# A change to a kernel

A Trainium2 kernel in raw Bass. Each change is traced through the code before it is run; then its result is given, and at the end why.

## The inputs

From the reference program:

~~~python
D_MODEL = 1024
BATCH = 1
SEQ = 256
DEPTH = 2
CHUNK = 64
N_A = DEPTH // 2
N_B = DEPTH - N_A
N_DENSE = (DEPTH + 1) // 2
N_MOE = DEPTH // 2
CONV_WIDTH = 31
HEAD_DIM = 64
N_HEADS = D_MODEL // HEAD_DIM
N_KV_HEADS = 4
GROUP = N_HEADS // N_KV_HEADS
WINDOW_CHUNKS = 2
NUM_BUCKETS = 32
MAX_DISTANCE = 128
D_FF = 2816
N_EXPERTS = 8
TOP_K = 2
D_FF_EXPERT = 3584
EPS = 1e-6
kernel_name = "yoco_conformer_swa_sink_moe"
_drawn_inputs = setup_inputs
def setup_inputs(seed: int = 0) -> dict:
    key = jax.random.key(seed)
    ks = jax.random.split(key, 32)
    f32 = jnp.float32
    def nrm(k, shape, fan_in):
        return jax.random.normal(k, shape, f32) * (fan_in ** -0.5)
    def gain(k, shape):
        return jnp.ones(shape, f32) + 0.01 * jax.random.normal(k, shape, f32)
    def small(k, shape, scale=0.01):
        return scale * jax.random.normal(k, shape, f32)
    D = D_MODEL
    return {
        "x": jax.random.normal(ks[0], (BATCH, SEQ, D), f32),
        "norm_mix_g": gain(ks[1], (DEPTH, D)),
        "norm_ffn_g": gain(ks[2], (DEPTH, D)),
        "conv_pw1_w": nrm(ks[3], (N_A, D, 2 * D), D),
        "conv_pw1_b": small(ks[4], (N_A, 2 * D)),
        "conv_dw_w": nrm(ks[5], (N_A, CONV_WIDTH, D), CONV_WIDTH),
        "conv_dw_b": small(ks[6], (N_A, D)),
        "conv_ln_g": gain(ks[7], (N_A, D)),
        "conv_ln_b": small(ks[8], (N_A, D)),
        "conv_pw2_w": nrm(ks[9], (N_A, D, D), D),
        "conv_pw2_b": small(ks[10], (N_A, D)),
        "kv_norm_g": gain(ks[11], (D,)),
        "w_k": nrm(ks[12], (D, N_KV_HEADS * HEAD_DIM), D),
        "w_v": nrm(ks[13], (D, N_KV_HEADS * HEAD_DIM), D),
        "w_q": nrm(ks[14], (N_B, D, N_HEADS * HEAD_DIM), D),
        "attn_sinks": small(ks[15], (N_B, N_HEADS), 0.5),
        "w_o": nrm(ks[16], (N_B, N_HEADS * HEAD_DIM, D), N_HEADS * HEAD_DIM),
        "rel_bias": small(ks[17], (NUM_BUCKETS, N_HEADS), 0.5),
        "ffd_w_gate": nrm(ks[18], (N_DENSE, D, D_FF), D),
        "ffd_w_up": nrm(ks[19], (N_DENSE, D, D_FF), D),
        "ffd_w_down": nrm(ks[20], (N_DENSE, D_FF, D), D_FF),
        "moe_router_w": nrm(ks[21], (N_MOE, D, N_EXPERTS), D),
        "moe_router_b": small(ks[22], (N_MOE, N_EXPERTS)),
        "moe_w_gate": nrm(ks[23], (N_MOE, N_EXPERTS, D, D_FF_EXPERT), D),
        "moe_w_up": nrm(ks[24], (N_MOE, N_EXPERTS, D, D_FF_EXPERT), D),
        "moe_w_down": nrm(ks[25], (N_MOE, N_EXPERTS, D_FF_EXPERT, D), D_FF_EXPERT),
        "final_norm_g": gain(ks[26], (D,)),
    }
def setup_inputs(seed=0):
    import zlib
    import numpy as np
    out = dict(_drawn_inputs(seed))
    spreads = {}
    factors = {'kv_norm_g': 8.0,
     'attn_sinks': 64.0,
     'final_norm_g': 31.468,
     'conv_ln_b': 2.895,
     'moe_router_b': 8.0}
    for name, (base, spread) in spreads.items():
        noise = np.random.default_rng([zlib.crc32(name.encode()), seed]).standard_normal(out[name].shape)
        drawn = base * np.exp(spread * noise) if base else spread * noise
        out[name] = __import__('jax').numpy.asarray(drawn.astype(out[name].dtype))
    for name, factor in factors.items():
        out[name] = (out[name] * factor).astype(out[name].dtype)
    return out
~~~

## The kernel

This version passes the check below. Parts that the changes do not touch are left out, as marked.

~~~python
import math
from contextlib import ExitStack
import numpy as np
import concourse.bass as bass
from concourse import mybir
P = 128
S = 256
D = 1024
TT = S // P
DC = D // P
HALF = 512
CONV = 31
# ... lines 13 to 20 left out
E, F_EXP = 8, 3584
EB = F_EXP // HALF
# ... lines 23 to 34 left out
U_MOE = U_O + O_UNITS
PASS_UNITS = 6 * EB
PASS_HALVES = 2 * PASS_UNITS
MAX_PASSES = 11
# ... lines 39 to 46 left out
I32 = mybir.dt.int32
# ... lines 48 to 76 left out
def trunk(nc, x, norm_mix_g, norm_ffn_g, conv_pw1_w, conv_pw1_b, conv_dw_w, conv_dw_b, conv_ln_g,
# ... lines 78 to 81 left out
    with ctx:
        def sb(name, shape, dt=F32):
            return ctx.enter_context(nc.sbuf_tensor(name, shape, dt))
        def sem(name):
            return ctx.enter_context(nc.semaphore(name))
        ring = sb("ring", [P, RING, UNIT])
        wh = sb("wh", [P, SPLITS, HUNIT], F32R)
        wl = sb("wl", [P, SPLITS, HUNIT], F32R)
        both = sb("both", [P, 2 * CHUNK + 2 * DC * S], F32R)
        ath = sb("ath", [P, 4, P], F32R)
        atl = sb("atl", [P, 4, P], F32R)
        hnl = sb("hnl", [P, TT, D], F32R)
        yh = sb("yh", [P, D], F32R)
# ... lines 95 to 101 stand in the diff
        prob = sb("prob", [P, 2, TT, GROUP, BAND])
        bias = sb("bias", [P, 2, TT, GROUP, BAND])
        gB = sb("gB", [P, D])
        rw = sb("rw", [P, DC, E])
        nsinks = sb("nsinks", [P, HEADS])
        X = sb("X", [P, TT, D])
        R1 = sb("R1", [P, 2048])
        R2 = sb("R2", [P, DC * (S + CONV - 1)])
        R3 = sb("R3", [P, 3136])
        ident = sb("ident", [P, P])
        ones = sb("ones", [P, P])
        cv = sb("cv", [P, CV_ROWS])
        sinks = sb("sinks", [P, HEADS])
        rb = sb("rb", [P, E])
        ss = sb("ss", [P, 5, TT])
        ms = sb("ms", [P, 5, TT])
        rstd = sb("rstd", [P, 5, TT])
        mhalf = sb("mhalf", [P, TT])
        eps = sb("eps", [P, 1])
# ... lines 121 to 128 stand in the diff
        upad = R2[:, :].rearrange("p (k s) -> p k s", k=DC)
        sq = R2[:, 0:2048].rearrange("p (k s) -> p k s", k=DC)
        dw = R3[:, 2816:3072].rearrange("p (k w) -> p k w", k=DC)
        rows = R3[:, 0:1024]
        pw2_bias = R3[:, 0:1024]
        cvrows = R3[0:CV_ROWS, 1024:1152]
        sig = R3[:, 1024:1536].rearrange("p (b s) -> p b s", b=2)
        vA = R3[:, 1536:1536 + DVE_CHUNKS * S].rearrange("p (k s) -> p k s", k=DVE_CHUNKS)
# ... lines 137 to 140 left out
        diag = R3[:, 2560:2816].rearrange("p (t c) -> p t c", t=TT)
# ... lines 142 to 148 left out
        fsil = R3[:, 0:1024].rearrange("p (b c) -> p b c", b=2)
        fact = R3[:, 1024:2048].rearrange("p (b j s) -> p b j s", b=2, j=2)
        frest = R2[:, 0:2048].rearrange("p (b a c s) -> p b a c s", b=2, a=2, c=2)
        QT = R2[:, 0:2048].rearrange("p (k s) -> p k s", k=DC)
        KT = R3[:, 0:CHUNK + KV_HEADS * S]
        KTg = KT[:, CHUNK:].rearrange("p (j a s) -> p j a s", j=2, a=2)
        VB = R3[:, 1088:2112].rearrange("p (c d) -> p c d", c=4)
        probT = R1[:, :].rearrange("p (b t h q) -> p b t h q", b=2, t=TT, h=GROUP)
        softm = small[:, 0:192].rearrange("p (g v t h) -> p g v t h", g=KV_HEADS, v=6, t=TT)
        xgh = both[:, 2 * CHUNK + 2 * D:2 * CHUNK + 3 * D].rearrange("p (k s) -> p k s", k=DC)
        xgl = both[:, 2 * CHUNK + 3 * D:2 * CHUNK + 4 * D].rearrange("p (k s) -> p k s", k=DC)
        hn = prob[:, :, :, :, :].rearrange("p b t h k -> p b (t h k)")
# ... lines 161 to 171 stand in the diff
            return col(a).rearrange("p (t e) -> p t e", t=TT)
        logit, best, first, second = by_tile(0), by_tile(16), by_tile(32), by_tile(48)
        bestf, mask, rankm, comb = by_tile(64), by_tile(80), by_tile(96), by_tile(112)
        gap, gexp, g1, g2 = col(128, 2), col(130, 2), col(132, 2), col(134, 2)
        over, cum, wide, extra = col(136, 8), col(144, 8), col(152, 8), col(160, 4)
        tabf = col(200, 36)
        best_i = tab[:, 40:56].bitcast(U32).rearrange("p (t e) -> p t e", t=TT)
# ... lines 179 to 223 left out
        dve = sem("dve_chain")
# ... lines 225 to 243 left out
        hnh_ready = sem("hnh_ready")
        hnl_ready = sem("hnl_ready")
# ... lines 246 to 249 left out
        dgap = sem("gap_ready")
        egap = sem("gap_exp")
        mask_ready = sem("mask_ready")
        rank_done = sem("rank_done")
        table_ready = sem("table_ready")
        slots_ready = sem("slots_ready")
        rows_done = sem("rows_done")
        rows_ready = sem("rows_ready")
# ... lines 258 to 264 stand in the diff
        bias_cut = sem("bias_cut")
        q_high = sem("q_high")
        q_low = sem("q_low")
        q_ready = sem("q_ready")
# ... lines 269 to 277 left out
        place_done = sem("place_done")
        place_ready = sem("place_ready")
# ... lines 280 to 283 left out
        y_high = sem("y_high")
        y_low = sem("y_low")
        o_done = sem("o_done")
        o_added = sem("o_added")
# ... lines 288 to 295 left out
        def product_done(eng, n, later=0):
            if n < U_FFD:
                eng.wait_ge(units_used, n + 1)
            else:
                eng.wait_ge(halves_used, later * PASS_HALVES + half_no(n, 1) + 1)
        dense_at = {u: U_FFD + n for n, u in enumerate(dense_units())}
        expert_at = {u: U_MOE + n for n, u in enumerate(expert_units())}
# ... lines 303 to 324 left out
        def _(sp):
# ... lines 326 to 332 left out
            for t in range(TT):
                sp.dma_start(X[:, t, :], x[0, t * P:(t + 1) * P, :]).then_inc(x_in[t], 16)
# ... lines 335 to 382 left out
            sp.wait_ge(table_ready, 1)
            passes = sp.value_load(tab[0:1, 32:33], min_val=E, max_val=MAX_PASSES)
# ... lines 385 to 390 left out
            for t in range(TT):
                for half in range(2):
                    cols = slice(half * HALF, (half + 1) * HALF)
                    sp.wait_ge(final_ready, 2 * t + half + 1)
                    sp.dma_start(out[0, t * P:(t + 1) * P, cols], X[:, t, cols]).then_inc(stored, 16)
            sp.wait_ge(stored, 16 * 2 * TT)
        @block.gpsimd
        def _(pool):
            pool.memset(ident[:, :], 0.0).then_inc(consts, 1)
            pool.memset(ones[:, :], 1.0 / D).then_inc(consts, 1)
# ... lines 401 to 404 left out
            pool.affine_select(out=ident[:, :], in_=ident[:, :], compare_op=ALU.not_equal, fill=1.0, base=0,
                               pattern=[[-1, P]], channel_multiplier=1).then_inc(consts, 1)
# ... lines 407 to 422 left out
                root(1, t)
            pool.wait_ge(var_done, TT)
            pool.memset(ones[:, :], 1.0).then_inc(consts, 1)
            for t in range(TT):
# ... lines 427 to 432 stand in the diff
                               pattern=[[1, P]], channel_multiplier=-1).then_inc(consts, 1)
            pool.memset(KT[:, 0:CHUNK], 0.0).then_inc(kv_pads, 1)
            pool.memset(VB[0:64, 0, :], 0.0).then_inc(kv_pads, 1)
            pool.wait_ge(bias_out, 16)
            def load_bias(g):
                src = bass.AP(tensor=scratch.tensor, offset=GROUP * g * CHUNK * DELTAS + CHUNK - 1,
# ... lines 439 to 449 left out
            for g in range(KV_HEADS):
                pool.wait_ge(rden_ready, g + 1)
                for t in range(TT):
                    pool.tensor_tensor(prob[:, g % 2, t], prob[:, g % 2, t],
                                       spread(softm[:, g, 5, t, :].rearrange("p (h a) -> p h a", a=1), 2, BAND),
                                       ALU.mult).then_inc(prob_ready, 1)
                if g < 2:
                    pool.wait_ge(biased, 2 * g + 2)
                    load_bias(g + 2)
                    cut_bias(g + 2)
            for t in range(TT):
# ... lines 461 to 466 stand in the diff
        def _(sa):
            vectors = [(CV_MIX0, norm_mix_g.rearrange("l (k p) -> (l k) p", p=P)),
                       (CV_FFN0, norm_ffn_g.rearrange("l (k p) -> (l k) p", p=P)),
                       (CV_KV, kv_norm_g.rearrange("(k p) -> k p", p=P)),
# ... lines 471 to 486 left out
            def norm_out(n, dst, gain):
                for k in (0, 1, 4, 5):
                    sa.wait_ge(xT_done, 4 * n + k // 2 + 1)
                    sa.mul(dst[:, k, :], xT_bank(k), cv[:, gain + k:gain + k + 1]).then_inc(hT_act, 1)
# ... lines 491 to 494 left out
            def make_taps(some):
                for m, (c, w) in some:
                    if m >= DIAGS:
                        sa.wait_ge(tap_used, m - DIAGS + 1)
                    sa.mul(taps[:, m % DIAGS, :], ident[:, :], dw[:, c, w:w + 1]).then_inc(tap_act, 1)
# ... lines 500 to 524 left out
            for t in range(TT):
                for part, (lo, hi) in enumerate(((0, DVE_CHUNKS), (DVE_CHUNKS, DC))):
                    sa.wait_ge(vc_ready, 2 * t + part + 1)
# ... lines 528 to 540 left out
            def high_parts(n, later=0):
                for h in range(2):
# ... lines 543 to 546 left out
                    sa.copy(wh[:, place(n, h), :], ring_half(n, h)).then_inc(wh_ready, 1)
            def norm_high(n, dst, gain):
                for k in range(DC):
                    sa.wait_ge(xT_done, 4 * n + k // 2 + 1)
                    sa.mul(dst[:, k, :], xT_bank(k), cv[:, gain + k:gain + k + 1]).then_inc(h_high, 1)
            def fact_high(i):
# ... lines 553 to 555 left out
                sa.copy(fact_parts(i)[0], fact[:, i % 2]).then_inc(facth_ready, 1)
# ... lines 557 to 560 left out
            for i in range(FB):
# ... lines 562 to 564 left out
                for c in range(2):
                    sa.copy(frest[:, i % 2, 0, c, :], PB[4 + c][:, S:]).then_inc(frest_ready, 1)
# ... lines 567 to 570 left out
                for c in range(2):
                    sa.copy(frest[:, i % 2, 1, c, :], PB[6 + c][:, S:]).then_inc(frest_ready, 1)
# ... lines 573 to 582 left out
            for k in range(DC):
                if k % 2 == 0:
                    sa.wait_ge(h_low, DC + k + 2)
                sa.mul(qh[:, k, :], xT_bank(k), cv[:, CV_MIX1 + k:CV_MIX1 + k + 1]).then_inc(q_high, 1)
# ... lines 587 to 592 left out
            sa.copy(VB[:, 1:4:2, :], PB[1][:, :].rearrange("p (c d) -> p c d", c=2)).then_inc(v_evicted, 1)
            high_parts(U_Q + 1)
            def queries(g):
                product_done(sa, U_Q + g)
                sa.mul(QT[:, 2 * g:2 * g + 2, :], q_bank(g)[:, :], HD ** -0.5).then_inc(q_ready, 1)
# ... lines 598 to 605 left out
            def probs_T(g):
                for t in range(TT):
                    sa.wait_ge(pT_done, TT * g + t + 1)
                    sa.copy(probT[:, g % 2, t], PB[own_bank(g) + t][:, :]).then_inc(pT_act, 1)
# ... lines 610 to 628 left out
            def router_in_T(t):
                sa.wait_ge(hrT_done, t + 1)
                sa.copy(tokens(hrT[:, 0:4, :], t), PB[4 + 2 * t][:, :].rearrange("p (k s) -> p k s", k=4))\
                    .then_inc(hrT_act, 1)
            def token_high(t):
                sa.wait_ge(hn_ready, t + 1)
                sa.wait_ge(rstd_ready, 3 * TT + t + 1)
                sa.mul(hnh[:, t, :], hn[:, t, :], rstd[:, 3, t:t + 1]).then_inc(hnh_ready, 1)
            norm_square(3, 0, R1)
            router_in_T(0)
            norm_square(3, 1, R1)
            router_in_T(1)
            token_high(0)
            high_parts(expert_at["g", 0, 1])
# ... lines 643 to 651 stand in the diff
                    sa.wait_ge(gathered, 2 * i + q + 1)
                    sa.copy(xgh[:, 4 * q:4 * q + 4, :], PB[5 + q][:, :].rearrange("p (k s) -> p k s", k=4))\
                        .then_inc(xgh_ready, 1)
            def split_high(i, kind, b):
                for part in range(2):
                    high_parts(expert_at[kind, b, part], i)
            def silu(i, b):
                product_done(sa, expert_at["g", b, 1], i)
                sa.activation(act, PB[0][:, :], ACT.Silu).then_inc(sil_ready, 1)
            def act_high(i, b):
# ... lines 662 to 697 stand in the diff
            with sa.Fori(0, final) as i:
                expert_pass(i, False)
            with sa.Fori(final, passes) as i:
                expert_pass(i, True)
            for t in range(TT):
                sa.wait_ge(x_final, t + 1)
                sa.activation(R1[:, t * D:(t + 1) * D], X[:, t, :], ACT.Square,
                              accum_out=ss[:, 4, t:t + 1]).then_inc(squares, 1)
        @block.tensor
        def _(pe):
            used = [0]
            def consume(ins):
                used[0] += 1
                ins.then_inc(units_used, 1)
# ... lines 712 to 717 left out
            pe.transpose(PB[0][:, 0:CV_ROWS], cvrows, ident[0:CV_ROWS, 0:CV_ROWS]).then_inc(cv_T, 1)
# ... lines 719 to 950 left out
            for t in range(TT):
                pe.wait_ge(hrT_act, t + 1)
                pe.wait_ge(hrT_dve, t + 1)
                for k in range(DC):
                    mm = pe.matmul(PB[t][:, 0:E], hrT[:, k, t * P:(t + 1) * P], rw[:, k, :],
# ... lines 956 to 959 left out
            pe.wait_ge(consts, 10)
            pe.matmul(PB[2][:, 0:E], tri, mask[:, 0, :], start=True, stop=True)
            pe.matmul(PB[2][:, E:2 * E], tri, mask[:, 1, :], start=True, stop=False)
            pe.matmul(PB[2][:, E:2 * E], ones[:, :], mask[:, 0, :], start=False, stop=True).then_inc(rank_done, 1)
# ... lines 964 to 971 stand in the diff
                            mm = pe.matmul(PB[5 + half][:, :], pick[:, t, :],
# ... lines 973 to 981 stand in the diff
                    mm.then_inc(gathered, 1)
            def expert_in(i, kind, b):
                bank = PB[0 if kind == "g" else 1]
                if b:
                    pe.wait_ge(sil_ready if kind == "g" else act_ready, i * EB + b)
                for part in range(2):
                    n = expert_at[kind, b, part]
                    if kind == "g" and b == 0:
                        pe.wait_ge(xgl_ready, 2 * i + (part + 1))
                    for h in range(2):
                        split_done(pe, n, h, i)
                        for q in range(2):
                            k = 4 * part + 2 * h + q
# ... lines 995 to 997 left out
            def expert_out(i, b, parts_of=range(2)):
                pe.wait_ge(atl_ready, i * EB + (b + 1))
                for part in parts_of:
                    n = expert_at["d", b, part]
                    for h in range(2):
                        split_done(pe, n, h, i)
                        j = 2 * part + h
                        for half in range(2):
                            mm = three_passes(PB[3 + half][:, :], (ath[:, j, :], atl[:, j, :]),
                                              parts(n, h, slice(half * HALF, (half + 1) * HALF)),
                                              b == 0 and j == 0, b == EB - 1 and j == 3)
                        mm.then_inc(halves_used, 1)
            def transpose_act(i, b):
                pe.wait_ge(act_ready, i * EB + (b + 1))
# ... lines 1012 to 1058 stand in the diff
            with pe.Fori(0, final) as i:
                expert_pass(i, False)
            with pe.Fori(final, passes) as i:
                expert_pass(i, True)
            assert used[0] == U_FFD
        @block.vector
        def _(ve):
            chain = [0]
            def link(ins):
                chain[0] += 1
                ins.then_inc(dve, 1)
                ve.wait_ge(dve, chain[0])
# ... lines 1071 to 1085 left out
            def add_mix(n, t):
# ... lines 1087 to 1090 left out
                for half in range(2):
                    xs = X[:, t, half * HALF:(half + 1) * HALF]
                    ve.tensor_tensor(xs, x_bank(t, half)[:, :], xs, ALU.add).then_inc(x_upd, 1)
# ... lines 1094 to 1109 left out
            for t in range(TT):
                ve.tensor_tensor(X[:, t, :], X[:, t, :], pw2_bias, ALU.add).then_inc(x_biased, 1)
            ve.wait_ge(cv_ready, 2)
            def glu(c):
                ve.wait_ge(sig_ready, c + 1)
                ve.scalar_tensor_tensor(out=upad[:, c, CONV - 1:], in0=PB[c // 2 % 2][:, (c % 2) * S:(c % 2 + 1) * S],
                                        scalar=cv[:, CV_PW1B + c:CV_PW1B + c + 1], in1=sig[:, c % 2, :],
                                        op0=ALU.add, op1=ALU.mult).then_inc(glu_ready, 1)
            def conv_tap(c, w):
                v = v_chunk(c)
                if w == 0:
                    ins = ve.tensor_scalar(v, upad[:, c, 0:S], dw[:, c, 0:1], cv[:, CV_DWB + c:CV_DWB + c + 1],
                                           ALU.mult, ALU.add)
                else:
                    ins = ve.scalar_tensor_tensor(out=v, in0=upad[:, c, w:w + S], scalar=dw[:, c, w:w + 1], in1=v,
# ... lines 1125 to 1131 left out
            for m, (c, w) in enumerate(vector_taps()):
# ... lines 1133 to 1140 left out
                ins = conv_tap(c, w)
                if w == CONV - 1:
                    ins.then_inc(v_dve, 1)
                else:
                    ins.then_inc(dve, 1)
# ... lines 1146 to 1163 left out
            def low_parts(n, later=0):
                for h in range(2):
                    ve.wait_ge(wh_ready, later * PASS_HALVES + (half_no(n, h) + 1))
                    ve.tensor_tensor(wl[:, place(n, h), :], ring_half(n, h), wh[:, place(n, h), :].bitcast(F32),
                                     ALU.subtract).then_inc(wl_ready, 1)
            norm_parts = [0]
            def norm_low(high_part, low_part, gain):
                for k in range(DC):
# ... lines 1172 to 1174 left out
                    ve.scalar_tensor_tensor(out=low_part[:, k, :], in0=xT_bank(k), scalar=cv[:, gain + k:gain + k + 1],
                                            in1=high_part[:, k, :].bitcast(F32), op0=ALU.mult,
                                            op1=ALU.subtract).then_inc(h_low, 1)
            ve.wait_ge(router_in, 32)
            ve.tensor_tensor(rw[:, :, :], rw[:, :, :],
                             spread(cv[:, CV_FFN1:CV_FFN1 + DC].rearrange("p (k a) -> p k a", a=1), 2, E),
                             ALU.mult).then_inc(rwg_ready, 1)
            ve.wait_ge(late_in, 32)
            ve.tensor_scalar(nsinks[:, :], sinks[:, :], -1.0, None, ALU.mult).then_inc(nsinks_ready, 1)
# ... lines 1184 to 1191 left out
            for i in range(FB):
                product_done(ve, dense_at["g", i])
                for c in range(2):
                    ve.wait_ge(frest_ready, 4 * i + c + 1)
                    ins = ve.tensor_tensor(fsil[:, i % 2, c * S:(c + 1) * S], PB[4 + c][:, 0:S], frest[:, i % 2, 0, c, :],
                                           ALU.add)
                ins.then_inc(fsum_ready, 1)
# ... lines 1199 to 1204 left out
                ve.tensor_tensor(fact[:, i % 2].rearrange("p j s -> p (j s)"),
                                 fact[:, i % 2].rearrange("p j s -> p (j s)"), fsil[:, i % 2, :],
                                 ALU.mult).then_inc(fact_ready, 1)
# ... lines 1208 to 1222 left out
            for k in range(DC):
                if k % 2 == 0:
                    ve.wait_ge(q_high, k + 2)
                ve.scalar_tensor_tensor(out=ql[:, k, :], in0=xT_bank(k), scalar=cv[:, CV_MIX1 + k:CV_MIX1 + k + 1],
                                        in1=qh[:, k, :].bitcast(F32), op0=ALU.mult, op1=ALU.subtract)\
                    .then_inc(q_low, 1)
            low_parts(U_Q)
            product_done(ve, U_KV)
# ... lines 1231 to 1233 left out
            product_done(ve, U_KV + 1)
            ve.tensor_copy(VB[64:128, 0, :], PB[1][0:64, 0:S]).then_inc(v_evicted, 1)
            ve.tensor_copy(VB[0:64, 2, :], PB[1][64:128, 0:S]).then_inc(v_evicted, 1)
            ve.tensor_copy(VB[64:128, 2, :], PB[1][0:64, S:2 * S]).then_inc(v_evicted, 1)
            low_parts(U_Q + 1)
            low_parts(U_Q + 2)
# ... lines 1240 to 1245 stand in the diff
            link(ve.memset(tabf[:, 16 + E:16 + MAX_PASSES], float(P)))
            def softmax_front(g):
                ve.wait_ge(bias_in[g], 64)
                ve.wait_ge(bias_cut, g + 1)
# ... lines 1250 to 1252 left out
                for r in range(2):
                    ve.tensor_tensor(prob[:, g % 2, :, r::2, :],
                                     PB[own_bank(g) + r][:, :].rearrange("p (t h k) -> p t h k", t=TT, h=2),
                                     bias[:, g % 2, :, r::2, :], ALU.add).then_inc(biased, 1)
                ve.wait_ge(biased, 2 * g + 2)
                link(ve.tensor_reduce(softm[:, g, 0], prob[:, g % 2], AX.X, ALU.max))
# ... lines 1259 to 1263 left out
                ve.tensor_tensor(softm[:, g, 2], softm[:, g, 1], sk, ALU.add).then_inc(nmax_ready, 1)
            def softmax_sum(g):
                ve.wait_ge(exp_done, g + 1)
                link(ve.tensor_tensor(softm[:, g, 3], softm[:, g, 3], softm[:, g, 4], ALU.add))
                ve.reciprocal(softm[:, g, 5], softm[:, g, 3]).then_inc(rden_ready, 1)
            def heads_out(g):
# ... lines 1270 to 1275 left out
                ve.tensor_tensor(lo, o, hi.bitcast(F32), ALU.subtract).then_inc(o_ready, 1)
# ... lines 1277 to 1301 left out
            def token_low(t):
                ve.wait_ge(hnh_ready, t + 1)
                ve.scalar_tensor_tensor(out=hnl[:, t, :], in0=hn[:, t, :], scalar=rstd[:, 3, t:t + 1],
                                        in1=hnh[:, t, :].bitcast(F32), op0=ALU.mult,
                                        op1=ALU.subtract).then_inc(hnl_ready, 1)
# ... lines 1307 to 1322 left out
            ve.tensor_tensor(mask, first, second, ALU.add).then_inc(mask_ready, 1)
            ve.tensor_tensor(gap.rearrange("p (t a) -> p t a", a=1), best[:, :, 1:2], best[:, :, 0:1], ALU.subtract)\
                .then_inc(dgap, 1)
            token_low(1)
            ve.wait_ge(mask_ready, 1)
            ve.wait_ge(rank_done, 1)
            link(ve.scalar_tensor_tensor(out=rankm, in0=PB[2][:, 0:2 * E].rearrange("p (t e) -> p t e", t=TT),
                                         scalar=1.0, in1=mask, op0=ALU.add, op1=ALU.mult))
            link(ve.tensor_scalar(rankm, rankm, -1.0, None, ALU.add))
# ... lines 1332 to 1365 stand in the diff
                    ve.tensor_tensor(xgl[:, 4 * q:4 * q + 4, :], PB[5 + q][:, :].rearrange("p (k s) -> p k s", k=4),
                                     xgh[:, 4 * q:4 * q + 4, :].bitcast(F32), ALU.subtract).then_inc(xgl_ready, 1)
            def split_low(i, kind, b):
                for part in range(2):
                    low_parts(expert_at[kind, b, part], i)
            link(ve.tensor_scalar(over, PB[3][:, 0:E], float(P), None, ALU.is_gt))
            link(ve.tensor_tensor_scan(cum, ones[:, 0:E], over, 0.0, ALU.mult, ALU.add))
            link(ve.tensor_tensor(wide, over, iota[:, 0:E], ALU.mult))
            for j in range(MAX_PASSES - E):
                link(ve.scalar_tensor_tensor(out=best[:, 0, :], in0=cum, scalar=float(j + 1), in1=wide,
                                             op0=ALU.is_equal, op1=ALU.mult, accum_out=tabf[:, E + j:E + j + 1]))
            link(ve.tensor_scalar(tabf[:, 32:33], cum[:, E - 1:E], float(E), None, ALU.add))
            link(ve.tensor_scalar(tabf[:, 33:34], cum[:, E - 1:E], float(E - 1), None, ALU.add))
# ... lines 1379 to 1388 stand in the diff
                ve.wait_ge(ath_ready, i * EB + (b + 1))
                ve.tensor_tensor(atl[:, :, :], PB[2][:, :].rearrange("p (j s) -> p j s", j=4),
                                 ath[:, :, :].bitcast(F32), ALU.subtract).then_inc(atl_ready, 1)
            def gate_up(i, b):
# ... lines 1393 to 1401 stand in the diff
                gate_up(i, 0)
                split_low(i, "u", 1)
                act_low(i, 0)
                split_low(i, "d", 0)
                gate_up(i, 1)
                for b in range(2, EB):
                    split_low(i, "g", b)
                    split_low(i, "u", b)
# ... lines 1410 to 1446 stand in the diff
                root_done(4, t)
                ve.scalar_tensor_tensor(out=X[:, t, cols], in0=X[:, t, cols], scalar=rstd[:, 4, t:t + 1],
                                        in1=gF[:, cols], op0=ALU.mult, op1=ALU.mult).then_inc(final_ready, 1)
            ve.wait_ge(gf_in, 16)
# ... lines 1451 to 1460 left out
    half, exact = BUCKETS // 2, BUCKETS // 4
# ... lines 1462 to 1483 left out
~~~

## The check

Each version is built for the chip and then run in the instruction-level simulator with its race detector on. The run must end, and the outputs must be finite and agree with the reference within bounds. A version can fail by a data race, a semaphore race, a deadlock, NaN or inf, wrong values, a read of memory that it has not written, or a refusal by the build. The simulator fills memory that was never written with NaN and refuses most reads of bytes that still belong to an earlier tile. The race detector takes semaphore waits and drains, with what follows from them, as order. Queue order serves between TensorE's matmuls and transposes, except in the row-tile case below; on another engine it does not order a compute instruction's write after an earlier compute instruction's read, whatever the distance. It also counts as data races, when nothing orders them, two engines on one PSUM bank and 32-partition quadrant, reads included; two matmuls from different row tiles of one tiling mode into one bank and quadrant; and two Pool instructions in which different Q7 cores both read or both write the same 16 partitions, the cores being counted from each operand's start partition. A wait on an engine's compute instruction covers its earlier compute instructions. Most reads of SBUF or PSUM bytes last written under another tensor's name are refused, padding included.

## Change 1, to the kernel above

~~~diff
--- before.py
+++ after.py
@@ -95,7 +95,7 @@
         yl = sb("yl", [P, D], F32R)
         pick = sb("pick", [P, TT, P], F32R)
         placeT = sb("placeT", [P, S], F32R)
-        gate_slot = sb("gate_slot", [P, 1])
+        gate_now = sb("gate_now", [P, 1])
         xg_rows = sb("xg_rows", [P, D])
         qh = sb("qh", [P, DC, S], F32R)
         ql = sb("ql", [P, DC, S], F32R)
@@ -121,8 +121,18 @@
         warm = sb("warm", [P, 2])
         small = sb("small", [P, 236])
         tab = sb("tab", [P, 64], I32)
+        row_next = sb("row_next", [P, 1], I32)
+        row_now = sb("row_now", [P, 1], I32)
+        row_seen = sb("row_seen", [P, 3])
+        slot_i = sb("slot_i", [P, 2], I32)
+        slot_sums = sb("slot_sums", [P, 4])
+        slot_no = sb("slot_no", [P, 2])
+        spare_row = sb("spare_row", [P, 1])
+        token_cols = sb("token_cols", [P, TT, 3])
         PB = [ctx.enter_context(nc.psum_tensor(f"bank{b}", [P, HALF], F32)) for b in range(8)]
         scratch = nc.dram_tensor("bias_scratch", [HEADS, CHUNK, DELTAS], F32).ap()
+        token_rows = nc.dram_tensor("token_rows", [S + P, D], F32).ap()
+        sum_rows = nc.dram_tensor("sum_rows", [S + P, D], F32).ap()
         hT = R1[:, :].rearrange("p (k s) -> p k s", k=DC)
         hTb = both[:, CHUNK:CHUNK + 2 * DC * S].rearrange("p (k a s) -> p k a s", k=DC, a=2)
         hTh, hTl = hTb[:, :, 0, :], hTb[:, :, 1, :]
@@ -161,11 +171,11 @@
         hnh = both[:, CHUNK:CHUNK + TT * D].rearrange("p (t d) -> p t d", t=TT)
         hrT = R2[:, 0:2048].rearrange("p (k s) -> p k s", k=DC)
         act = R3[:, 0:512]
-        pickg = R3[:, 1280:1536].rearrange("p (t s) -> p t s", t=TT)
         iota = R3[:, 2816:3072]
         tri = R3[:, 2368:2496]
         iota_i = R3[:, 2112:2368].bitcast(I32)
         gF = R2[:, 0:1024]
+        y_rows = R2[:, 1024:2048]
         def col(a, n=TT * E):
             return small[:, a:a + n]
         def by_tile(a):
@@ -258,7 +268,22 @@
         gathered = sem("gathered")
         xgh_ready = sem("xgh_ready")
         xgl_ready = sem("xgl_ready")
-        gates_ready = sem("gates_ready")
+        gains_ready = sem("gains_ready")
+        gate_step = sem("gate_step")
+        cols_ready = sem("cols_ready")
+        slot_count = sem("slot_count")
+        row_step = sem("row_step")
+        idx_done = sem("idx_done")
+        idx_ready = sem("idx_ready")
+        gate_moved = sem("gate_moved")
+        idx_moved = sem("idx_moved")
+        sums_begun = sem("sums_begun")
+        tokens_out = sem("tokens_out")
+        hn_scaled = sem("hn_scaled")
+        rows_in = sem("rows_in")
+        y_ready = sem("y_ready")
+        y_added = sem("y_added")
+        x_back = [sem(f"x_back{t}") for t in range(TT)]
         counts_done = sem("counts_done")
         rwg_ready = sem("rwg_ready")
         nsinks_ready = sem("nsinks_ready")
@@ -427,6 +452,7 @@
                 root(2, t)
             pool.wait_ge(xT_done, 3 * 4)
             pool.iota(iota_i, pattern=[[1, S]], base=0, channel_multiplier=0).then_inc(consts, 1)
+            pool.iota(slot_i[:, :], pattern=[[-P, 2]], base=0, channel_multiplier=1).then_inc(slot_count, 1)
             pool.memset(tri, 1.0).then_inc(consts, 1)
             pool.wait_ge(consts, 9)
             pool.affine_select(out=tri, in_=tri, compare_op=ALU.is_gt, fill=0.0, base=0,
@@ -461,6 +487,45 @@
                 pool.wait_ge(x_upd, B_X + 2 * (t + 1))
                 pool.tensor_tensor(hn[:, t, :], X[:, t, :], gB[:, :], ALU.mult).then_inc(hn_ready, 1)
                 root(3, t)
+            pool.wait_ge(gains_ready, 1)
+            for t in range(TT):
+                pool.tensor_scalar(first[:, t, :], first[:, t, :], g1[:, t:t + 1], None, ALU.mult)
+                ins = pool.tensor_scalar(second[:, t, :], second[:, t, :], g2[:, t:t + 1], None, ALU.mult)
+            ins.then_inc(gate_step, 1)
+            pool.wait_ge(gate_step, 1)
+            pool.tensor_tensor(comb, first, second, ALU.add).then_inc(gate_step, 1)
+            pool.wait_ge(gate_step, 2)
+            pool.tensor_copy(token_cols[:, :, 2:3], comb[:, :, 0:1]).then_inc(cols_ready, 1)
+            pool.wait_ge(hnh_ready, TT)
+            pool.wait_ge(hnl_ready, TT)
+            for t in range(TT):
+                pool.tensor_scalar(hn[:, t, :], hn[:, t, :], rstd[:, 3, t:t + 1], None, ALU.mult).then_inc(hn_scaled, 1)
+            pool.wait_ge(hn_scaled, TT)
+            for t, part in enumerate((0, 1, 0)):
+                pool.dma_start(token_rows[t * P:(t + 1) * P, :], hn[:, part, :]).then_inc(tokens_out, 16)
+            for t, part in enumerate((0, 1, 0)):
+                pool.dma_start(sum_rows[t * P:(t + 1) * P, :], X[:, part, :]).then_inc(sums_begun, 16)
+            pool.wait_ge(tokens_out, 48)
+            pool.wait_ge(sums_begun, 48)
+            pool.wait_ge(table_ready, 1)
+            final = pool.value_load(tab[0:1, 33:34], min_val=E - 1, max_val=MAX_PASSES - 1)
+            with pool.Fori(0, final) as i:
+                pool.wait_ge(idx_ready, i + 1)
+                pool.tensor_tensor(row_seen[:, 0:1], spare_row[:, :], spare_row[:, :], ALU.add)
+                pool.tensor_copy(row_now[:, :], row_next[:, :]).then_inc(idx_moved, 1)
+                pool.wait_ge(idx_ready, i + 2)
+                pool.tensor_tensor(row_seen[:, 1:2], spare_row[:, :], spare_row[:, :], ALU.add)
+                pool.indirect_dma_start(out=xg_rows[:, :], out_offset=None, in_=token_rows[:, :],
+                                        in_offset=bass.IndirectOffsetOnAxis(ap=row_next[:, 0:1], axis=0))\
+                    .then_inc(rows_in, 16)
+                pool.wait_ge(y_ready, 2 * i + 2)
+                pool.tensor_tensor(row_seen[:, 2:3], spare_row[:, :], spare_row[:, :], ALU.add)
+                pool.indirect_dma_start(out=sum_rows[:, :],
+                                        out_offset=bass.IndirectOffsetOnAxis(ap=row_now[:, 0:1], axis=0),
+                                        in_=y_rows[:, :], in_offset=None, compute_op=ALU.add).then_inc(y_added, 16)
+                pool.wait_ge(y_added, 16 * i + 16)
+            for t in range(TT):
+                pool.dma_start(X[:, t, :], sum_rows[t * P:(t + 1) * P, :]).then_inc(x_back[t], 16)
             for t in range(TT):
                 root(4, t)
         @block.scalar
@@ -643,9 +708,9 @@
             token_high(1)
             sa.wait_ge(dgap, 1)
             sa.activation(gexp, gap, ACT.Exp).then_inc(egap, 1)
-            def take_rows(i):
+            def take_rows():
                 for half in range(2):
-                    sa.wait_ge(rows_done, 2 * i + half + 1)
+                    sa.wait_ge(rows_done, half + 1)
                     sa.copy(xg_rows[:, half * HALF:(half + 1) * HALF], PB[5 + half][:, :]).then_inc(rows_ready, 1)
             def take_xg(i):
                 for q in range(2):
@@ -662,36 +727,43 @@
                 sa.wait_ge(actT_done, i * EB + (b + 1))
                 sa.copy(ath[:, :, :], PB[2][:, :].rearrange("p (j s) -> p j s", j=4)).then_inc(ath_ready, 1)
             def expert_pass(i, last):
-                split_high(i, "u", 0)
                 silu(i, 0)
                 split_high(i, "g", 1)
                 split_high(i, "u", 1)
                 act_high(i, 0)
                 silu(i, 1)
                 split_high(i, "d", 0)
-                sa.wait_ge(place_done, i + 1)
-                sa.copy(placeT[:, :], PB[7][:, 0:S]).then_inc(place_ready, 1)
-                sa.copy(gate_slot[:, :], PB[7][:, S:S + 1]).then_inc(place_ready, 1)
+                sa.wait_ge(idx_ready, i + 1)
+                sa.copy(gate_now[:, :], slot_sums[:, 2:3]).then_inc(gate_moved, 1)
+                if last:
+                    sa.wait_ge(place_done, 1)
+                    sa.copy(placeT[:, :], PB[7][:, 0:S]).then_inc(place_ready, 1)
                 for b in range(2, EB):
                     split_high(i, "g", b)
                     split_high(i, "u", b)
                     act_high(i, b - 1)
                     silu(i, b)
                     split_high(i, "d", b - 1)
+                if not last:
+                    product_done(sa, expert_at["u", EB - 1, 1], i)
+                    take_xg(i + 1)
                 high_parts(expert_at["d", EB - 1, 0], i)
                 act_high(i, EB - 1)
-                take_rows(i + 1)
                 high_parts(expert_at["d", EB - 1, 1], i)
-                take_xg(i + 1)
                 if not last:
                     split_high(i + 1, "g", 0)
                 product_done(sa, expert_at["d", EB - 1, 1], i)
-                sa.wait_ge(place_ready, 2 * i + 2)
                 for half in range(2):
-                    sa.mul(yh[:, half * HALF:(half + 1) * HALF], PB[3 + half][:, :], gate_slot[:, 0:1])\
-                        .then_inc(y_high, 1)
-            take_rows(0)
+                    cols = slice(half * HALF, (half + 1) * HALF)
+                    if last:
+                        sa.mul(yh[:, cols], PB[3 + half][:, :], gate_now[:, 0:1]).then_inc(y_high, 1)
+                    else:
+                        sa.mul(y_rows[:, cols], PB[3 + half][:, :], gate_now[:, 0:1]).then_inc(y_ready, 1)
+                if not last:
+                    split_high(i + 1, "u", 0)
+            take_rows()
             take_xg(0)
+            split_high(0, "u", 0)
             sa.wait_ge(table_ready, 1)
             passes = sa.value_load(tab[0:1, 32:33], min_val=E, max_val=MAX_PASSES)
             final = sa.value_load(tab[0:1, 33:34], min_val=E - 1, max_val=MAX_PASSES - 1)
@@ -964,8 +1036,8 @@
             pe.matmul(PB[3][:, 0:E], ones[:, :], mask[:, 0, :], start=True, stop=False)
             pe.matmul(PB[3][:, 0:E], ones[:, :], mask[:, 1, :], start=False, stop=True).then_inc(counts_done, 1)
             keep_busy(7, 4)
-            def gather(i):
-                pe.wait_ge(slots_ready, i + 1)
+            def gather_first():
+                pe.wait_ge(slots_ready, 1)
                 for half in range(2):
                     for t in range(TT):
                         for n, part in enumerate((hnh, hnl)):
@@ -973,9 +1045,16 @@
                                            part[:, t, half * HALF:(half + 1) * HALF],
                                            start=(t == 0 and n == 0), stop=(t == 1 and n == 1))
                     mm.then_inc(rows_done, 1)
-            def gather_T(i):
+            def slot_rows(i):
+                pe.wait_ge(slots_ready, i + 1)
+                pe.wait_ge(cols_ready, i + 1)
+                for t in range(TT):
+                    mm = pe.matmul(PB[7][:, 0:3], pick[:, t, :].bitcast(F32), token_cols[:, t, :], start=(t == 0),
+                                   stop=(t == TT - 1))
+                mm.then_inc(idx_done, 1)
+            def gather_T(i, begun):
                 for q in range(2):
-                    pe.wait_ge(rows_ready, 2 * i + q + 1)
+                    begun(q)
                     for k in range(4):
                         ch = (4 * q + k) * P
                         mm = pe.transpose(PB[5 + q][:, k * P:(k + 1) * P], xg_rows[:, ch:ch + P], ident[:, :])
@@ -1012,47 +1091,46 @@
                 for j in range(4):
                     mm = pe.transpose(PB[2][:, j * P:(j + 1) * P], act[:, j * P:(j + 1) * P], ident[:, :])
                 mm.then_inc(actT_done, 1)
-            def combine(i, t, banks=(5, 6)):
+            def combine(t, banks):
                 for half in range(2):
                     if t == 0:
-                        pe.wait_ge(y_low, 2 * i + (half + 1))
-                    elif banks[0] == 5:
-                        pe.wait_ge(o_added, i * 4 + (half + 1))
+                        pe.wait_ge(y_low, half + 1)
                     for n, part in enumerate((yh, yl)):
                         mm = pe.matmul(PB[banks[half]][:, :], placeT[:, t * P:(t + 1) * P],
                                        part[:, half * HALF:(half + 1) * HALF], start=(n == 0), stop=(n == 1))
                     mm.then_inc(o_done, 1)
             def expert_pass(i, last):
-                pe.wait_ge(gates_ready, i + 1)
-                for t in range(TT):
-                    pe.matmul(PB[7][:, S:S + 1], pickg[:, t, :], ones[:, 0:1], start=(t == 0), stop=(t == TT - 1))
-                for t in range(TT):
-                    mm = pe.transpose(PB[7][:, t * P:(t + 1) * P], pick[:, t, :].bitcast(F32), ident[:, :])
-                mm.then_inc(place_done, 1)
+                if last:
+                    for t in range(TT):
+                        mm = pe.transpose(PB[7][:, t * P:(t + 1) * P], pick[:, t, :].bitcast(F32), ident[:, :])
+                    mm.then_inc(place_done, 1)
                 for b in range(1, EB):
                     expert_in(i, "g", b)
                     transpose_act(i, b - 1)
+                    if b == EB - 1 and not last:
+                        pe.wait_ge(rows_in, 16 * i + 16)
+                        gather_T(i + 1, lambda q: None)
                     expert_in(i, "u", b)
                     expert_out(i, b - 1)
+                    if b == 3 and not last:
+                        slot_rows(i + 1)
                 transpose_act(i, EB - 1)
-                gather(i + 1)
-                expert_out(i, EB - 1, (0,))
-                gather_T(i + 1)
-                expert_out(i, EB - 1, (1,))
+                expert_out(i, EB - 1)
                 if not last:
                     expert_in(i + 1, "g", 0)
-                combine(i, 0)
-                if not last:
                     expert_in(i + 1, "u", 0)
-                    combine(i, 1)
+                    pe.wait_ge(y_ready, 2 * i + 2)
                 else:
-                    combine(i, 1, (0, 1))
+                    pe.wait_ge(place_ready, 1)
+                    combine(0, (5, 6))
+                    combine(1, (0, 1))
             pe.wait_ge(hnh_ready, TT)
             pe.wait_ge(hnl_ready, TT)
-            gather(0)
-            gather_T(0)
+            gather_first()
+            gather_T(0, lambda q: pe.wait_ge(rows_ready, q + 1))
             expert_in(0, "g", 0)
             expert_in(0, "u", 0)
+            slot_rows(0)
             pe.wait_ge(table_ready, 1)
             passes = pe.value_load(tab[0:1, 32:33], min_val=E, max_val=MAX_PASSES)
             final = pe.value_load(tab[0:1, 33:34], min_val=E - 1, max_val=MAX_PASSES - 1)
@@ -1240,6 +1318,13 @@
             ve.wait_ge(bias_out, 16)
             ve.wait_ge(nsinks_ready, 1)
             ve.wait_ge(consts, 8)
+            ve.wait_ge(slot_count, 1)
+            link(ve.tensor_copy(slot_no[:, :], slot_i[:, :]))
+            link(ve.tensor_scalar(spare_row[:, :], slot_no[:, 0:1], float(S), None, ALU.add))
+            link(ve.memset(token_cols[:, :, 1:2], 1.0))
+            for t in range(TT):
+                link(ve.tensor_scalar(token_cols[:, t, 0:1], slot_no[:, 0:1], float(t * P - S), None, ALU.add))
+            link(ve.tensor_scalar(slot_no[:, 1:2], slot_no[:, 0:1], -1.0, None, ALU.mult))
             link(ve.tensor_copy(iota, iota_i))
             link(ve.memset(tabf, 0.0))
             link(ve.tensor_copy(tabf[:, 0:E], iota[:, 0:E]))
@@ -1332,34 +1417,27 @@
             for t in range(TT):
                 ins = ve.tensor_scalar(pick[:, t, :], iota[:, 0:P], rankm[:, t, 0:1], None, ALU.is_equal)
             ins.then_inc(slots_ready, 1)
+            ve.wait_ge(egap, 1)
+            link(ve.tensor_scalar(g2, gexp, 1.0, None, ALU.add))
+            link(ve.reciprocal(g1, g2))
+            ve.tensor_tensor(g2, gexp, g1, ALU.mult).then_inc(gains_ready, 1)
             ve.wait_ge(counts_done, 1)
-            ve.wait_ge(dgap, 1)
-            def first_gates():
-                ve.wait_ge(egap, 1)
-                link(ve.tensor_scalar(g2, gexp, 1.0, None, ALU.add))
-                link(ve.reciprocal(g1, g2))
-                link(ve.tensor_tensor(g2, gexp, g1, ALU.mult))
-                for t in range(TT):
-                    link(ve.tensor_scalar(first[:, t, :], first[:, t, :], g1[:, t:t + 1], None, ALU.mult))
-                    link(ve.scalar_tensor_tensor(out=comb[:, t, :], in0=second[:, t, :], scalar=g2[:, t:t + 1],
-                                                 in1=first[:, t, :], op0=ALU.mult, op1=ALU.add))
-                for t in range(TT):
-                    ins = ve.tensor_scalar(pickg[:, t, :], iota[:, 0:P], rankm[:, t, 0:1], comb[:, t, 0:1],
-                                           ALU.is_equal, ALU.mult)
-                ins.then_inc(gates_ready, 1)
-            def pick_slots(e, r0):
+            def slots(i):
+                e = ve.value_load(tab[0:1, bass.ds(i, 1)], min_val=0, max_val=E - 1)
+                r0 = ve.value_load(tab[0:1, bass.ds(i + 16, 1)], min_val=0, max_val=P)
                 for t in range(TT):
                     ins = ve.tensor_scalar(pick[:, t, :], iota[:, bass.ds(r0, P)], rankm[:, t, bass.ds(e, 1)], None,
                                            ALU.is_equal)
                 ins.then_inc(slots_ready, 1)
-                for t in range(TT):
-                    ins = ve.tensor_scalar(pickg[:, t, :], iota[:, bass.ds(r0, P)], rankm[:, t, bass.ds(e, 1)],
-                                           comb[:, t, bass.ds(e, 1)], ALU.is_equal, ALU.mult)
-                ins.then_inc(gates_ready, 1)
-            def slots(i):
-                e = ve.value_load(tab[0:1, bass.ds(i, 1)], min_val=0, max_val=E - 1)
-                r0 = ve.value_load(tab[0:1, bass.ds(i + 16, 1)], min_val=0, max_val=P)
-                pick_slots(e, r0)
+                ve.tensor_copy(token_cols[:, :, 2:3], comb[:, :, bass.ds(e, 1)]).then_inc(cols_ready, 1)
+            def take_rows(i):
+                ve.wait_ge(idx_done, i + 1)
+                ve.tensor_copy(slot_sums[:, 0:3], PB[7][:, 0:3]).then_inc(row_step, 1)
+                ve.wait_ge(row_step, 2 * i + 1)
+                ve.scalar_tensor_tensor(out=slot_sums[:, 3:4], in0=slot_sums[:, 1:2], scalar=slot_no[:, 1:2],
+                                        in1=slot_sums[:, 0:1], op0=ALU.mult, op1=ALU.add).then_inc(row_step, 1)
+                ve.wait_ge(row_step, 2 * i + 2)
+                ve.tensor_tensor(row_next[:, :], slot_sums[:, 3:4], spare_row[:, :], ALU.add).then_inc(idx_ready, 1)
             def take_xg(i):
                 for q in range(2):
                     ve.wait_ge(xgh_ready, 2 * i + q + 1)
@@ -1379,10 +1457,9 @@
             ve.tensor_copy(tab[:, 0:36], tabf).then_inc(table_ready, 1)
             take_xg(0)
             low_parts(expert_at["g", 0, 1])
-            low_parts(expert_at["u", 0, 0])
-            first_gates()
-            low_parts(expert_at["u", 0, 1])
+            split_low(0, "u", 0)
             split_low(0, "g", 1)
+            take_rows(0)
             ve.wait_ge(table_ready, 1)
             passes = ve.value_load(tab[0:1, 32:33], min_val=E, max_val=MAX_PASSES)
             def act_low(i, b):
@@ -1393,9 +1470,10 @@
                 ve.wait_ge(sil_ready, i * EB + (b + 1))
                 product_done(ve, expert_at["u", b, 1], i)
                 ve.tensor_tensor(act, PB[1][:, :], act, ALU.mult).then_inc(act_ready, 1)
-            def add_share(i, t, banks=(5, 6)):
+            def add_share(t, banks):
+                ve.wait_ge(x_back[t], 16)
                 for half in range(2):
-                    ve.wait_ge(o_done, i * 4 + (2 * t + half + 1))
+                    ve.wait_ge(o_done, 2 * t + half + 1)
                     xs = X[:, t, half * HALF:(half + 1) * HALF]
                     ve.tensor_tensor(xs, PB[banks[half]][:, :], xs, ALU.add).then_inc(o_added, 1)
             def expert_pass(i, last):
@@ -1410,37 +1488,38 @@
                     act_low(i, b - 1)
                     split_low(i, "d", b - 1)
                     gate_up(i, b)
-                    if b == 3:
-                        ve.wait_ge(place_done, i + 1)
+                    if not last and b == 2:
                         slots(i + 1)
+                    if not last and b == 3:
+                        ve.wait_ge(gate_moved, i + 1)
+                        ve.wait_ge(idx_moved, i + 1)
+                        take_rows(i + 1)
+                if not last:
+                    take_xg(i + 1)
                 low_parts(expert_at["d", EB - 1, 0], i)
                 act_low(i, EB - 1)
                 low_parts(expert_at["d", EB - 1, 1], i)
-                take_xg(i + 1)
                 if not last:
                     split_low(i + 1, "g", 0)
-                for half in range(2):
-                    cols = slice(half * HALF, (half + 1) * HALF)
-                    ve.wait_ge(y_high, 2 * i + (half + 1))
-                    ve.scalar_tensor_tensor(out=yl[:, cols], in0=PB[3 + half][:, :], scalar=gate_slot[:, 0:1],
-                                            in1=yh[:, cols].bitcast(F32), op0=ALU.mult,
-                                            op1=ALU.subtract).then_inc(y_low, 1)
-                if not last:
                     split_low(i + 1, "u", 0)
-                add_share(i, 0)
-                if last:
-                    ve.wait_ge(o_added, i * 4 + 2)
+                    split_low(i + 1, "g", 1)
+                else:
+                    for half in range(2):
+                        cols = slice(half * HALF, (half + 1) * HALF)
+                        ve.wait_ge(y_high, half + 1)
+                        ve.scalar_tensor_tensor(out=yl[:, cols], in0=PB[3 + half][:, :], scalar=gate_now[:, 0:1],
+                                                in1=yh[:, cols].bitcast(F32), op0=ALU.mult,
+                                                op1=ALU.subtract).then_inc(y_low, 1)
+                    add_share(0, (5, 6))
+                    ve.wait_ge(o_added, 2)
                     ve.nop().then_inc(x_final, 1)
-                    add_share(i, 1, (0, 1))
-                else:
-                    split_low(i + 1, "g", 1)
-                    add_share(i, 1)
+                    add_share(1, (0, 1))
             final = ve.value_load(tab[0:1, 33:34], min_val=E - 1, max_val=MAX_PASSES - 1)
             with ve.Fori(0, final) as i:
                 expert_pass(i, False)
             with ve.Fori(final, passes) as i:
                 expert_pass(i, True)
-            ve.wait_ge(o_added, passes * 4)
+            ve.wait_ge(o_added, 4)
             ve.nop().then_inc(x_final, 1)
             def final_scale(t, half):
                 cols = slice(half * HALF, (half + 1) * HALF)
~~~

### Trace

**Step 1. Hunks in order.**
- `gate_slot` becomes `gate_now`. Small tensors are added: `row_next`, `row_now`, `row_seen`, `slot_i`, `slot_sums`, `slot_no`, `spare_row`, `token_cols`. DRAM gains `token_rows` and `sum_rows`, [384, 1024].
- `pickg` goes; `y_rows = R2[:, 1024:2048]` appears.
- `gates_ready` goes; 15 semaphores and two `x_back` come.
- Pool: an iota, gates into `comb`, `hn` scaled, DMAs out, a loop of gather and scatter-add, then X back.
- ScalarE: `take_rows` only once, `gate_now` copy, `y_rows` or `yh`, u0 split moved to the pass end.
- TensorE: `gather_first`, `slot_rows` into PB[7] columns 0:3, `gather_T` earlier, `combine` in the last pass only.
- VectorE: constants, `slots` at b == 2, `take_rows` at b == 3, `add_share` in the last pass only.

**Step 2. Index arithmetic.** The iota gives p − 128c, so `slot_no[:, 0]` = p, and column 1 is overwritten by −p. `spare_row` = p + 256; `token_cols[:, t, 0]` = p + 128t − 256, column 1 is 1.0, column 2 the gate. A filled slot p holding token n sums to (n − 256, 1, gate). The next operations give n − 256 − p, then + p + 256 = n. An empty slot gives 256 + p. For p = 5, n = 130: −126, −131, 130. Rows are distinct and at most 383, inside 384. The DMA page's warning on repeated scatter indices is met by this.

**Step 3. First writers.** `token_cols` columns 0 and 1 are linked VectorE writes; column 2 comes from Pool with `cols_ready` 1. PE waits `slots_ready` 1 and `cols_ready` 1 in `slot_rows(0)`. All 384 rows of both DRAM tensors are written, by `enumerate((0, 1, 0))`, and waited for at 48 each. Spare rows hold finite data and their gate is 0. `row_seen` is never read.

**Step 4. Can the gate work on Pool race?** `gains_ready` follows VectorE's mask and rank work, so in-place `first` and `second` are free. `gate_step` 1 and 2 separate Pool's dependent operations. VectorE meanwhile uses `best`, `over`, `cum` and `wide`, other columns. VectorE next reads `comb` in `slots(1)`, after `idx_done` 1, which follows `cols_ready` 1. The two incrementers of `cols_ready` are thereby ordered. All Pool operands start at partition 0, so no core crosses another's partitions.

**Step 5. Scaling `hn` in place.** Readers are `token_high` and `token_low`. Pool waits `hnh_ready` and `hnl_ready` at TT. The DMA waits `hn_scaled`. Every earlier use of `hn` is behind those waits.

**Step 6. First trip, i = 0.** Before the loop PE does g0, u0, `slot_rows(0)`; VectorE `take_rows(0)` raises `idx_ready` to 1. Pool copies `row_now` (`idx_moved` 1), then waits `idx_ready` 2. VectorE `slots(1)` at b == 2 rewrites `pick` and column 2; `slot_rows(0)` was covered by `idx_done` 1. At b == 3 PE runs `slot_rows(1)` (`slots_ready` 2, `cols_ready` 2). VectorE waits `gate_moved` 1 and `idx_moved` 1 before touching `slot_sums` and `row_next`. Pool then gathers, with `rows_in` 16. PE waits 16 at b == 6 and transposes into PB[5] and PB[6], whose last readers were covered by `xgl_ready` in g0.

Is `row_now` visible to the scatter with no Pool wait on `idx_moved`? Pool's `idx_ready` 2 follows VectorE's `idx_moved` 1 wait, so yes.

**Step 7. Reuse on a middle trip, i = 3.** `row_next` is rewritten at `take_rows(4)`: has gather 2 stopped reading it? PE waited `rows_in` 48 in pass 2 before `slot_rows(4)`, and VectorE waits `idx_done` 5. `xg_rows` is overwritten by gather 3 only after `idx_ready` 5, behind `gather_T(3)` in TensorE's order. `row_now` is rewritten after `y_added` 48. `slot_sums[:, 3:4]` is rewritten after `idx_moved` 4, itself behind `idx_ready` 4, the completion of its reader. `row_seen` columns recur behind the next `idx_moved` round trip.

**Step 8. Does `y_rows` get overwritten while a scatter reads it?** ScalarE's pass 3 writes have no wait on `y_added`. Yet `take_xg(4)` waits `gathered`, which follows `rows_in` 64; gather 3 was issued by Pool after `y_added` 48. Scatter 2 is therefore complete. The last pass writes `yh` instead.

**Step 9. `gate_now` on one engine.** The ScalarE page gives no safe same-engine read after write, so a wait is needed. Non-last: `gathered` leads back through `idx_ready` i + 2 to `gate_moved` i + 1. Last pass: VectorE does not wait `gate_moved`, but later `ath_ready` increments cover the copy, and `atl_ready` and then `halves_used` bring that to ScalarE's `product_done`. The next overwrite follows `act_high(i, 0)`; its PE transpose is behind `y_ready` 2i, covering the previous pass's `mul`.

**Step 10. xgh reuse and progress.** ScalarE writes `xgh` for pass i + 1 after `product_done` of u6, the last matmul that reads it. VectorE follows through `xgh_ready`. PE's u6 and `expert_out(5)` need splits that ScalarE and VectorE issued before their waits. ScalarE's y `mul` needs `expert_out(6)`; PE waits for it only after g0 and u0 of the next pass, and u0's splits come directly after that `mul`. No circle appears. Half-unit order remains g, u, then d of the block before.

**Step 11. PSUM banks.** PB[7]: `slot_rows(i + 1)` waits `slots_ready` i + 2, behind VectorE's read for i. The last pass transposes into PB[7] after g0, whose low parts follow `take_rows(final)`. PB[3] and PB[4]: `y_ready` 2i + 2 guards the next `expert_out`. In the last pass `combine` uses PB[5] and PB[6], then PB[0] and PB[1]; `act_ready` in `transpose_act` covers `silu` and `gate_up` readers.

**Step 12. End.** With passes = 8, final = 7: Pool scatters seven times, waits `y_added` 112, and loads X with `x_back`. Experts 0 to 6 arrive by accumulation, the last by `add_share`, which waits `x_back[t]` and `o_done` 1 to 4; `o_added` ends at 4. X's old bytes were read under `sums_begun`. `place_ready` 1 and `y_low` 1, 2 match one last pass.

**Step 13. Operands.** Pool never touches PSUM; accumulate and indirect DMAs go from Pool, as the DMA page requires. `pick` is bitcast to F32 beside F32 `token_cols`. Semaphore growth is 16 net; the total is not fully printed. The gF load and `keep_busy` bodies are left out; gF's bytes end at 1024, clear of `y_rows`.

**Step 14. Weighing.** Nothing found stands. The riskiest new access is the rewrite of `y_rows` beside the scatter's read, closed by `pool.wait_ge(y_added, 16 * i + 16)` through `rows_in` and `gathered`. The forecast is a pass, with leftover doubt over unseen lines and indirect DMA details.

Verdict before the run: it passes the check (chance of passing: 80 in 100).

### Result

The version passed the check. It also gave the right result on a Trainium2 chip.

## Why change 1 passed

A near version failed with a data race:

~~~text
RaceCondition: Single-core race (core 0)
READ(slot_sums) without proper synchronization with prior op WRITE(slot_sums) which is DVE instruction #656, but this READ is only synchronized with DVE instructions through #654.
Prior Instruction I-7953 : DVE TensorCopy wait:S[idx_done]>=R[DVE_tmp_7950] out=[dt.float32@slot_sums_set:[[4, 128], [1, 3]]] in=[dt.float32@bank7_set:[[512, 128], [1, 3]]]  update:S[dve_chain]++1
[cut]
~~~

From that version to this one:

~~~diff
--- before.py
+++ after.py
@@ -273,4 +273,5 @@
         cols_ready = sem("cols_ready")
         slot_count = sem("slot_count")
+        row_step = sem("row_step")
         idx_done = sem("idx_done")
         idx_ready = sem("idx_ready")
@@ -1432,7 +1433,9 @@
             def take_rows(i):
                 ve.wait_ge(idx_done, i + 1)
-                link(ve.tensor_copy(slot_sums[:, 0:3], PB[7][:, 0:3]))
-                link(ve.scalar_tensor_tensor(out=slot_sums[:, 3:4], in0=slot_sums[:, 1:2], scalar=slot_no[:, 1:2],
-                                             in1=slot_sums[:, 0:1], op0=ALU.mult, op1=ALU.add))
+                ve.tensor_copy(slot_sums[:, 0:3], PB[7][:, 0:3]).then_inc(row_step, 1)
+                ve.wait_ge(row_step, 2 * i + 1)
+                ve.scalar_tensor_tensor(out=slot_sums[:, 3:4], in0=slot_sums[:, 1:2], scalar=slot_no[:, 1:2],
+                                        in1=slot_sums[:, 0:1], op0=ALU.mult, op1=ALU.add).then_inc(row_step, 1)
+                ve.wait_ge(row_step, 2 * i + 2)
                 ve.tensor_tensor(row_next[:, :], slot_sums[:, 3:4], spare_row[:, :], ALU.add).then_inc(idx_ready, 1)
             def take_xg(i):
~~~

The weakest place is the chain inside VectorE's `take_rows`. Three dependent operations run back to back: `slot_sums[:, 0:3]` is copied from `PB[7]`, column 3 is formed from it, then `row_next`. The Trainium skill's VectorE page states that the automatic DRAIN after every op does not make a same-engine read-after-write safe, so each step needs a wait or an explicit drain.

The near version used `link`, whose code is `chain[0] += 1` and `ve.wait_ge(dve, chain[0])`. `chain[0]` is a Python number, fixed when the body of `ve.Fori(0, final)` is built, while `dve` keeps rising at run time. The wait can hold back the first trip; on a later trip `dve` is already past it. The message fits: I-7953 waits on `idx_done` against a register, so it is the call inside the loop, and it updates `dve_chain`. The unsynchronised read of `slot_sums` is likely the following `scalar_tensor_tensor`; the message does not name it.

Here the waits follow the trip: `row_step` 1 and 2 in `take_rows(0)`, then `2 * i + 1` and `2 * i + 2` of the call's argument, so 3 and 4 at loop trip 0, 5 and 6 at trip 1. Only two operations per call raise `row_step`, so each count is exact. In the kernel before the change, the printed `link` calls stand outside the loop.

The trace in hindsight. The pass was reached from steps 6 to 11, which closed the reuse of `row_next`, `row_now`, `y_rows`, `gate_now` and `PB[7]`; the recounted values (48, 64, 112, `o_done` 1 to 4) hold. But the trace never tested `row_step`, the same-engine chain on which the near version failed; steps 4, 6 and 9 applied that question to Pool's gate operations, `row_now` and `gate_now`. Its choice of `y_rows` as riskiest is a sound closure, yet not the place the run exposes. Step 10's half-unit order, and the semaphore total and gF load that step 13 names, rest on left-out lines; the result settles that the build accepts the kernel, and the simulator found no deadlock.

To carry over. When dependent same-engine operations are placed in a `Fori` body that runs more than one trip, check that the target of each wait that orders them grows with the trip where the semaphore keeps rising: a Python-side counter such as `chain[0]` is frozen at build time and stops ordering after the first trip.
